# A change to a kernel

A Trainium2 kernel in raw Bass. Each change is traced through the code before it is run; then its result is given, and at the end why.

## The inputs

From the reference program:

~~~python
D_MODEL = 1024
BATCH = 1
SEQ = 256
DEPTH = 2
BLOCK = 128
HEAD_DIM = 64
N_HEADS_FOX = 16
N_HEADS_DIL = 16
WIDTH_FOX = N_HEADS_FOX * HEAD_DIM
WIDTH_DIL = N_HEADS_DIL * HEAD_DIM
DIL_PATTERNS = ((128, 1), (512, 4), (2048, 16))
N_HEADS_RET = 4
RET_QK_DIM = 256
RET_V_DIM = 512
RET_CHUNK = 128
ROT_BASE = 10000.0
EPS = 1e-6
NEG = -1e30
N_EVEN = (DEPTH + 1) // 2
N_ODD = DEPTH // 2
EVEN_IN = 4 * WIDTH_FOX + N_HEADS_FOX + 4 * WIDTH_DIL
EVEN_MIX = WIDTH_FOX + WIDTH_DIL
ODD_IN = 2 * N_HEADS_RET * RET_QK_DIM + 2 * N_HEADS_RET * RET_V_DIM
ODD_MIX = N_HEADS_RET * RET_V_DIM
f32 = jnp.float32
N_HEADS = 8
N_KV = 2
HPG = N_HEADS // N_KV
ATTN_W = N_HEADS * HEAD_DIM
KV_W = N_KV * HEAD_DIM
CONV_CH = D_MODEL - ATTN_W
CONV_W = 3
D_MIX = ATTN_W + CONV_CH
CMP_BLOCK = 32
CMP_STRIDE = 16
CMP_HIDDEN = 256
SEL_BLOCK = 64
SEL_TOPN = 16
WINDOW = 512
WIN_QBLOCK = 128
SEL_QCHUNK = 64
D_FF = 2816
N_EXPERTS = 8
TOP_K = 2
D_FF_EXPERT = 1408
N_DENSE = (DEPTH + 1) // 2
def setup_inputs(seed=0):
    out = dict(first_inputs(seed))
    for name, value in second_inputs(seed + 1).items():
        if name != "x":
            out[name + "_2"] = value
    return out
def setup_inputs(seed=0):
    import zlib
    import numpy as np
    out = dict(_drawn_inputs(seed))
    spreads = {}
    factors = {'even_norm': 4.29, 'cmp_pos_2': 4.638, 'cmp_b1_2': 8.0, 'cmp_b2_2': 8.0, 'odd_norm': 8.0}
    for name, (base, spread) in spreads.items():
        noise = np.random.default_rng([zlib.crc32(name.encode()), seed]).standard_normal(out[name].shape)
        drawn = base * np.exp(spread * noise) if base else spread * noise
        out[name] = jnp.asarray(drawn.astype(out[name].dtype))
    for name, factor in factors.items():
        out[name] = (out[name] * factor).astype(out[name].dtype)
    return out
~~~

## The kernel

This version passes the check below. Parts that the changes do not touch are left out, as marked.

~~~python
from contextlib import ExitStack
import numpy as np
import concourse.bass as bass
from concourse import mybir
P = 128
S = 256
NT = S // P
D = 1024
KD = D // P
SLOT = 2048
RING, RING_BEFORE = 3, 4
HD = 64
AHEAD = 3
HF = 16
RH, RQK, RV = 4, 256, 512
NH, NKV = 8, 2
NCMP = 15
CB, CS = 32, 16
DEPTH = 2
FT = 22
# ... lines 21 to 24 left out
SCALE = HD ** -0.5
ALPHA = (2 * DEPTH) ** 0.25
EPS, LN_EPS = 1e-6, 1e-5
# ... lines 28 to 31 left out
AX = mybir.AxisListType
EV_V, EV_G = (0, 20), (24, 28)
EV_OUT = 32
OD_V, OD_QK, OD_G, OD_OUT = 40, 48, 56, 64
L_IN = (72, 124)
I_KC, I_Q, I_KS, I_U, I_W1, I_C, I_B = 2, (1, 4), 3, (5, 7), (6, 8, 10, 11), (9, 12), (13, 14)
# ... lines 38 to 43 stand in the diff
PLACES_BEFORE = 2
PLACE = [s % PLACES_BEFORE for s in range(MOE)] + PAIR_PLACES * (PAIRS + 1)
def ring_of(s):
    return RING_BEFORE if s < MOE else RING
L_BANK = {I_U[0]: 2, I_U[1]: 1, I_C[0]: 2, I_C[1]: 1, I_B[0]: 2, I_B[1]: 1, **{m: 0 for m in I_W1}}
def bank_of(s):
    for a0 in L_IN:
        if s - a0 in L_BANK:
            return (a0 + L_BANK[s - a0]) % 3
    return s % 3
# ... lines 54 to 126 left out
class Ticks:
    def __init__(self, eng, sem):
        self.eng, self.sem, self.n = eng, sem, 0
    def __call__(self, ins):
        ins.then_inc(self.sem, 1)
        self.n += 1
    def sync(self):
        self.eng.wait_ge(self.sem, self.n)
def build(nc, a, out):
    ctx = ExitStack()
    with ctx:
        def sb(name, shape, dt=F32):
            return ctx.enter_context(nc.sbuf_tensor(name, shape, dt))
        def sem(name):
            return ctx.enter_context(nc.semaphore(name))
        raw = [sb(f"raw{j}", [P, SLOT]) for j in range(RING_BEFORE)]
        raw_end = nc.sbuf_base
        w_hi = [sb(f"w_hi{j}", [P, SLOT], F32R) for j in range(RING)]
# ... lines 145 to 151 stand in the diff
        x = sb("x", [P, NT, D])
        const = sb("const", [P, N_CONST])
        vec = sb("vec", [P, N_VEC])
        small = sb("small", [P, KD, 3, 2, 24], F32R)
        small_hi, small_lo = (small[:, :, :, j, :] for j in range(2))
        arena_at = nc.sbuf_base
        arena = sb("arena", [P, 8192])
        raw.append(nc.alloc_sbuf_tensor_at("raw_in_arena", [P, SLOT], F32, offset=arena_at + 4 * 4096))
        prob_at = nc.sbuf_base
        prob = sb("prob", [P, 2 * AHEAD, 384])
        o_room = sb("o_room", [P, 512])
        probT = sb("probT", [P, 2, 384])
        stat = sb("stat", [P, 2 * AHEAD, 6])
        tiny = sb("tiny", [P, 256])
        part_at = nc.sbuf_base
        part = sb("part", [P, 2, 512])
        fox_rows = nc.alloc_sbuf_tensor_at("fox_rows", [P, S], F32R, offset=part_at)
        fox_pick = sb("fox_pick", [P, HF], F32R)
        extra = sb("extra", [P, N_EXTRA])
# ... lines 171 to 178 left out
        end_rows = y_spare[1][:, :, :].rearrange("p a b -> p (a b)")[:, FT * P:FT * P + 2 * D]
# ... lines 180 to 214 left out
        g_ps = [ctx.enter_context(nc.psum_tensor(f"g_ps{j}", [P, 512], F32)) for j in range(3)]
        a_ps = [ctx.enter_context(nc.psum_tensor(f"a_ps{j}", [P, 512], F32)) for j in range(4)]
        o_ps = ctx.enter_context(nc.psum_tensor("o_ps", [P, 512], F32))
        zero_col = sb("zero_col", [P, 1])
# ... lines 219 to 228 left out
        t_hi, t_lo = (u.rearrange("p a b -> p (a b)")[:, FT * P:FT * P + NT * D].rearrange("p (a b) -> p a b", a=NT)
                      for u in (y_hi[:, :, :], y_lo[:, :, :]))
        ym_hi, ym_lo = (u.rearrange("p a b -> p (a b)")[:, 0:FT * P].rearrange("p (a b) -> p a b", a=FT)
                        for u in (y_hi[:, :, :], y_lo[:, :, :]))
        gate_of = extra[:, 448:450]
        row_of = sb("row_of", [P, 2], mybir.dt.int32)
# ... lines 235 to 242 left out
        loops = sb("loops", [1, 2], mybir.dt.int32)
# ... lines 244 to 246 left out
        def gate_view(s):
            flat = prob[:, :, :].rearrange("p a b -> p (a b)")
            return flat[:, (s % 3) * 512:(s % 3 + 1) * 512]
# ... lines 250 to 252 left out
        def gate_of_unit(u):
            return gate_view(u)[:, 0:S].rearrange("p (m c) -> p m c", m=2)
        def unit_half(u, which):
            return g_ps[u % 3][:, :].rearrange("p (m g c) -> p m g c", m=2, g=2)[:, :, which, :]
        ident = const[:, C_ID:C_ID + P]
        raw_in = [sem(f"raw_in{j}") for j in range(PLACES)]
        hi_done, lo_done = sem("hi_done"), sem("lo_done")
        used = sem("used")
        g_free = [sem(f"g_free{j}") for j in range(3)]
        ident_in, const_in, vec_in, small_in = sem("ident_in"), sem("const_in"), sem("vec_in"), sem("small_in")
        x_in = [sem("x_in0"), sem("x_in1")]
        extra_in, rows_in, w2_in = sem("extra_in"), sem("rows_in"), sem("w2_in")
        odd_gain_in = sem("odd_gain_in")
        small_hi_done, small_done = sem("small_hi_done"), sem("small_done")
        act_own, dve_own, pool_own = sem("act_own"), sem("dve_own"), sem("pool_own")
        root_in, root_done = sem("root_in"), sem("root_done")
# ... lines 269 to 275 stand in the diff
        tr_done, pv_done, o_free = (sem(n) for n in ("tr_done", "pv_done", "o_free"))
        pt_done = [sem("pt_even"), sem("pt_odd")]
        gate_done, y_made, y_split = sem("gate_done"), sem("y_made"), sem("y_split")
        y_last_hi = sem("y_last_hi")
        r_sc, r_dec, r_out, r_norm, r_tr, r_hi, r_lo = (
            sem("r_" + n) for n in ("sc", "dec", "out", "norm", "tr", "hi", "lo"))
# ... lines 282 to 302 left out
        g_nth = {s: sum(1 for r in g_slots if r < s and bank_of(r) == bank_of(s)) for s in g_slots}
# ... lines 304 to 311 left out
        def pairs_even(b):
            q_, k_, v_ = qkv[b]
            at_k, at_v = (8, 0) if b == 0 else (16, EV_V[1])
            def copied(s):
                return (g_free[bank_of(s)], g_nth[s] + 1)
            return [dict(q=[q_[b0:b0 + 64, p, :] for b0 in (0, 64)], k=[k_[b0:b0 + 64, p, :] for b0 in (0, 64)],
                         v=[[v_[t][:, HD * h:HD * h + HD] for t in range(NT)] for h in (2 * p, 2 * p + 1)],
                         mask="dil" if b else "causal", fox=None if b else 2 * p, gate=None, group=p,
                         first=True, last=True, k_ready=copied(at_k + p // 2),
                         v_ready=copied(at_v + p // 4 * 2 + 1 if b else p // 2)) for p in range(HF // 2)]
        def kv_turn(l):
            s = L_IN[l] + I_W1[-1]
            return bank_of(s), g_nth[s]
# ... lines 325 to 366 left out
        def _(sp):
            def load(s, to, turn=0):
                if LAST_THERE[to] is not None:
                    sp.wait_ge(lo_done, LAST_THERE[to] + 1 + turn)
# ... lines 371 to 407 left out
        def _(pool):
# ... lines 409 to 423 left out
            def split_y(made, count, src, at, n, turn=0):
# ... lines 425 to 427 left out
                pool.wait_ge(pool_own, own.n + FT * turn)
# ... lines 429 to 438 left out
            def load_rows(i):
                pool.dma_start(gain_of(i), a["rows"][i - 2, 0]).then_inc(rows_in, 16)
                for b in range(2):
                    pool.dma_start(bias_of(i, b), a["rows"][i - 2, 1][:, 512 * b:512 * b + 512]).then_inc(rows_in, 16)
            def load_both_rows(i):
                pool.dma_start(view(5120 if i == 2 else 4096, (2, D)),
                               a["rows"][i - 2].rearrange("a p d -> p a d")).then_inc(rows_in, 16)
# ... lines 446 to 466 left out
            for l in range(DEPTH):
# ... lines 468 to 489 left out
                else:
# ... lines 491 to 508 left out
                    pool.dma_start(end_rows.rearrange("p (a d) -> p a d", a=2),
                                   a["rows"][4].rearrange("a p d -> p a d")).then_inc(rows_in, 16)
# ... lines 511 to 517 left out
        def _(pe):
# ... lines 519 to 529 left out
            def keep_busy(n, j, free):
                pe.wait_ge(g_free[j], free)
# ... lines 532 to 536 left out
            def weights(s, shape):
                kw = dict(zip("kc", shape))
                return pick((w_hi[w_place(s)], w_lo[w_place(s)]), lambda t: t[:, :].rearrange("p (k c) -> p k c", **kw))
            def rows_slot(s, amid=None):
                pe.wait_ge(lo_done, s + 1)
                if g_nth[s] > 0:
                    pe.wait_ge(g_free[bank_of(s)], g_nth[s])
                w = weights(s, (KD, S))
                for m in range(2):
                    if m and amid:
                        amid()
                    for k in range(KD):
                        mm = parts_mm(g_ps[bank_of(s)][:, m * S:(m + 1) * S],
                                      pick(w, lambda t: t[:, k, m * P:(m + 1) * P]),
                                      pick(from_x, lambda t: t[:, k, :]), k == 0, k == KD - 1)
                mm.then_inc(used, 1)
# ... lines 553 to 562 left out
            def out_slot(s, order, n, rows_ready=None):
                pe.wait_ge(lo_done, s + n + 1)
# ... lines 565 to 567 left out
            def out_tail(i, s, order, first, second, ready):
                end = len(order) - 1
                for t, slots in enumerate((first, second)):
                    for n in slots:
                        pe.wait_ge(lo_done, s + n + 1)
# ... lines 573 to 580 left out
            def turn_rows_of(i, t, b):
                rows = z if i < 2 else x
# ... lines 583 to 596 left out
            def wide_free(s, t):
                if g_nth[s + t] > 0:
                    pe.wait_ge(g_free[bank_of(s + t)], g_nth[s + t])
            def wide_slot(s, half):
                pe.wait_ge(lo_done, s + half + 1)
# ... lines 602 to 606 left out
            def wide_part(i, s, half):
                def part_of(t, ks):
                    if t == 0 and ks[0] == 0:
                        pe.wait_ge(lo_done, s + half + 1)
# ... lines 611 to 618 left out
            def token_part(i, s):
                def part_of(t, ks):
                    if t == 0 and ks[0] == 0:
                        pe.wait_ge(lo_done, s + 1)
                        if g_nth[s] > 0:
                            pe.wait_ge(g_free[bank_of(s)], g_nth[s])
# ... lines 625 to 669 left out
            def attention(jobs, a0, outs_read, between, l_of=None):
                def scores(i, jb):
# ... lines 672 to 676 left out
                    if jb["mask"] == "cmp":
                        for t in range(NT):
                            for p in range(NH // 2):
                                at, g = (4 * t + p) * NCMP, p // 2
                                for h in range(2):
                                    rows = slice(64 * h, 64 * h + 64)
# ... lines 683 to 711 left out
                def values(i, jb):
# ... lines 713 to 718 left out
                    if jb["mask"] == "cmp":
                        two = cmp_banks(l_of)
                        for bank, count in two:
                            pe.wait_ge(g_free[bank], count)
# ... lines 723 to 745 left out
            def plain_half(s, half):
                w = weights(s, (KD, S))
                if s < 2:
                    pe.wait_ge((half_lo, lo_done)[half], s + 1)
                elif half == 0:
                    pe.wait_ge(lo_done, s + 1)
                if half == 0 and g_nth[s] > 0:
                    pe.wait_ge(g_free[bank_of(s)], g_nth[s])
# ... lines 754 to 821 left out
            for s in range(OD_QK, OD_QK + 8):
                rows_slot(s)
            wide_slot(OD_G, 0)
            pe.wait_ge(r_qk, 8)
            for h in range(RH):
# ... lines 827 to 838 left out
                sT, hv = prob[:, 4 + h % 2, :], slice(h * RV, (h + 1) * RV)
# ... lines 840 to 857 left out
                if n == 3:
                    pe.wait_ge(r_ev, 8)
                pe.wait_ge(r_lo, 2 * OUT_ODD[n][0] + 2)
                out_slot(OD_OUT, OUT_ODD, n)
                if n < 2:
                    turn_outputs(6 + n)
# ... lines 864 to 873 stand in the diff
                            for t in range(NT):
                                tr = turned(o_ps[:, j * S + t * P:j * S + (t + 1) * P], part[:, j, t * P:(t + 1) * P])
                        tr.then_inc(ff_tr, 1)
                def down(c, t, n):
                    w = weights(s0 + FT + c, (2, D))
                    for k in range(2):
                        mm = parts_mm(out_bank(t, n)[:, :],
                                      pick(from_y, lambda u: u[:, 2 * c + k, t * P:(t + 1) * P]),
                                      pick(w, lambda u: u[:, k, n * 512:(n + 1) * 512]), c == 0 and k == 0,
                                      c == FT // 2 - 1 and k == 1)
                    return mm
                tiles = [(t, n) for t in range(NT) for n in range(2)]
                tail = range(FT // 2 - FFN_TAIL, FT // 2)
                for c in range(FT // 2 - FFN_TAIL):
                    pe.wait_ge(lo_done, s0 + FT + c + 1)
                    pe.wait_ge(y_split, Y_FFN + 2 * c + 2)
                    for t, n in tiles:
                        mm = down(c, t, n)
                    mm.then_inc(used, 1)
                pe.wait_ge(y_split, Y_FFN + FT)
                for n in range(2):
                    for c in tail:
                        pe.wait_ge(lo_done, s0 + FT + c + 1)
# ... lines 897 to 908 left out
            for l in range(DEPTH):
                s0 = L_IN[l]
                token_parts = [token_part(2 + 2 * l, s0 + m) for m in (0, I_Q[0])]
# ... lines 912 to 915 left out
                rows_slot(s0 + I_KC)
                pe.wait_ge(q_copied, l + 1)
                for m in range(2):
                    for t in range(NT):
                        at = m * S + t * P
                        tr = turned(g_ps[bank_of(s0 + I_Q[0])][:, at:at + P], q_rows[:, t, m * P:(m + 1) * P])
                tr.then_inc(q_turned, 1)
                fold_rows(1 + l)
                for s in (s0 + I_KS, s0 + I_Q[1]):
                    rows_slot(s)
                def compress(kind, h):
                    s, j = s0 + I_W1[2 * kind + h], kv_turn(l)[0]
                    if kind == 0 and h == 0:
                        pe.wait_ge(xc_split, l + 1)
                        pe.wait_ge(g_free[j], kv_turn(l)[1])
                    pe.wait_ge(lo_done, s + 1)
                    wh, wl = weights(s, (KD, S))
                    for k in range(KD):
                        out_, row = slice(kind * S, (kind + 1) * S), 16 * kind + KD * h + k
                        pe.matmul(g_ps[j][0:60, out_], xs[:, row, :, :].rearrange("p b c -> p (b c)"), wh[:, k, :],
                                  start=kind == 0 and h == 0 and k == 0, stop=False, skip_group_check=True)
                        mm = pe.matmul(g_ps[j][0:30, out_], xs[:, row, 0, :], wl[:, k, :],
                                       start=False, stop=h == 1 and k == KD - 1, skip_group_check=True)
# ... lines 939 to 956 left out
                def between(i):
# ... lines 958 to 964 left out
                    if i == STEP_OUT[0]:
                        pe.wait_ge(mx_done, 2 * (A_L[l] + 9))
                        pe.wait_ge(lo_done, L_WO[l] + 1)
# ... lines 968 to 970 left out
                    if i == STEP_OUT[1]:
                        for h in range(2):
                            pe.wait_ge(pt_done[h], A_L[l] + 9)
                        pe.wait_ge(lo_done, L_WO[l] + 2)
# ... lines 975 to 1026 left out
            def gate_up(i, earlier):
                pe.wait_ge(m_xlo, (4 if earlier else 2) + 4 * i)
                for u in range(UNITS):
                    bank = g_ps[u % 3]
# ... lines 1031 to 1034 left out
                    for half in range(2):
                        s = MOE + 2 * u + half
                        pe.wait_ge(lo_done, s + 1 + 33 * i)
# ... lines 1038 to 1062 left out
            def down(i, last):
# ... lines 1064 to 1068 left out
                for c in range(UNITS - 2 if last else UNITS):
                    s = MOE + FT + c
                    pe.wait_ge(lo_done, s + 1 + 33 * i)
# ... lines 1072 to 1099 left out
                for n in range(2):
                    for c in (UNITS - 2, UNITS - 1):
                        pe.wait_ge(lo_done, MOE + FT + c + 1 + 33 * i)
# ... lines 1103 to 1121 left out
        def _(act):
# ... lines 1123 to 1131 left out
            def ahead(s, turn=0):
                if s < MOE - RING_BEFORE:
                    split_hi(s + RING_BEFORE, turn, s + RING_BEFORE)
                elif s >= MOE - RING:
                    split_hi(s + RING, turn, s + RING + 33 * turn)
            def copy_slot(s, dst):
                act.wait_ge(used, s + 1)
                src = g_ps[bank_of(s)][:, :].rearrange("p (a b) -> p a b", a=2)
                act.activation(dst, src, ACT.Copy).then_inc(g_free[bank_of(s)], 1)
# ... lines 1141 to 1146 left out
            def attention(jobs, a0, between, group_copy=None):
                def exps(i, h):
# ... lines 1149 to 1155 left out
                    for t, (at, keys) in enumerate(spans(jobs[i])):
                        pr = prob[:, slot, at:at + keys]
                        ins = act.activation(pr, pr, ACT.Exp, bias=stat[:, slot, t:t + 1], scale=-1.0,
                                             accum_out=stat[:, slot, 2 + t:3 + t])
                    ins.then_inc(ex_done, 1)
# ... lines 1161 to 1184 left out
            def even_slot(s, prepare=True):
# ... lines 1186 to 1188 left out
                if s >= EV_G[0]:
                    ins = act.activation(gate_even(s - EV_G[0]), g_ps[bank_of(s)][:, :], ACT.Silu)
                elif b and m >= 8:
                    if s % 2:
                        for t in range(NT):
                            r = s - 1 + t
                            ins = act.activation(qkv[1][2][t][:, (m - 8) // 2 * 512:(m - 8) // 2 * 512 + 512],
                                                 g_ps[bank_of(r)][:, :], ACT.Copy)
                            ins.then_inc(g_free[bank_of(r)], 1)
                    ahead(s)
                    return
                elif s - EV_V[b] in range(4):
                    for t in range(NT):
                        ins = act.activation(qkv[b][2][t][:, m % 4 * S:(m % 4 + 1) * S], src[:, t, :], ACT.Copy,
                                             scale=tiny[:, 228 + t:229 + t] if s < 4 else 1.0)
                else:
                    which = m // 4 - (1 if b == 0 else 0)
                    ins = act.activation(qkv[b][which][:, 2 * (m % 4):2 * (m % 4) + 2, :], src, ACT.Copy)
                ins.then_inc(g_free[bank_of(s)], 1)
# ... lines 1208 to 1227 left out
            for b in range(2):
                act.wait_ge(zT_made, 4 * b + 4)
                act.activation(x_hi[:, 4 * b:4 * b + 4, :], xT[:, 4 * b:4 * b + 4, :], ACT.Copy).then_inc(n_hi, 2)
# ... lines 1231 to 1250 left out
            for b in (0, 64):
                ins = act.activation(fox_rows[b:b + HF, :], a_ps[1][0:HF, 0:S], ACT.Copy, scale=-1.0 / SCALE)
            ins.then_inc(f_hi, 1)
# ... lines 1254 to 1267 left out
            for m in range(8):
                if m % 2:
                    act.wait_ge(used, OD_V + m + 1)
                    for t in range(NT):
                        j = bank_of(OD_V + m - 1 + t)
                        act.activation(rv[:, t, (m - 1) * S:(m + 1) * S], g_ps[j][:, :], ACT.Copy).then_inc(g_free[j], 1)
# ... lines 1274 to 1277 left out
            def gate_slot(u):
                act.wait_ge(used, OD_G + u + 1)
                for e in ((u - 1, u) if u % 2 else ()):
# ... lines 1281 to 1283 left out
                    act.activation(gate_view(s), g_ps[bank_of(s)][:, :], ACT.Silu).then_inc(g_free[bank_of(s)], 1)
# ... lines 1285 to 1316 left out
            for l in range(DEPTH):
                s0 = L_IN[l]
                j = bank_of(s0)
                act.wait_ge(used, s0 + 1)
                act.activation(sv[:, :, :, :].rearrange("p t b d -> p t (b d)"), g_ps[j][:, :].rearrange("p (a b) -> p a b", a=2),
                               ACT.Copy).then_inc(g_free[j], 1)
                j = bank_of(s0 + I_Q[0])
                act.wait_ge(used, s0 + I_Q[0] + 1)
                act.activation(q_rows, g_ps[j][:, :].rearrange("p (a b) -> p a b", a=2), ACT.Copy).then_inc(q_copied, 1)
# ... lines 1326 to 1330 left out
                act.activation(sq[:, 0:2, :], g_ps[j][:, :].rearrange("p (a b) -> p a b", a=2), ACT.Copy).then_inc(g_free[j], 1)
# ... lines 1332 to 1338 left out
                for g in range(NKV):
                    for d in range(2):
                        ins = act.activation(skd[64 * d:64 * d + 64, :, g, :],
                                             g_ps[bank_of(s)][64 * g:64 * g + 64, :].rearrange("p (a b) -> p a b", a=2),
                                             ACT.Copy)
                ins.then_inc(g_free[bank_of(s)], 1)
# ... lines 1345 to 1347 left out
                def gelus():
                    act.wait_ge(hid_turned, l + 1)
                    act.wait_ge(z_pad, 2 + l)
                    for kind in range(2):
                        for m in range(2):
                            b1 = V_B1 + 4 * l + 2 * kind + m
                            c = 2 * kind + m
                            src = g_ps[kv_turn(l)[0]][:, c * 64:c * 64 + 30]
                            if kind == 0:
                                act.activation(hid[:, 0, m, :], src, ACT.Gelu_apprx_tanh, bias=vec[:, b1:b1 + 1])
                            else:
                                src = src.rearrange("p (g c) -> p g c", g=2)
                                for g in range(NKV):
                                    ins = act.activation(hid_v[:, m, g, :, 0:NCMP],
                                                         src[:, g, :].unsqueeze(1).to_broadcast([P, 4, NCMP]),
                                                         ACT.Gelu_apprx_tanh, bias=vec[:, b1:b1 + 1])
                    ins.then_inc(hid_done, 1)
                def between(i):
                    if i == STEP_GELU:
                        gelus()
                    for m in L_STEPS.get(i, ()):
                        if m in I_U:
                            k = 2 * I_U.index(m)
                            copy_slot(s0 + m, cu[:, k:k + 2, :])
                            continue
                        if m == I_B[1]:
                            for j in range(2):
                                s = s0 + I_B[j]
                                act.wait_ge(g_free[bank_of(s)], g_nth[s] + 1)
                                act.activation(y_hi[:, 4 + 2 * j:6 + 2 * j, :],
                                               part[:, j, :].rearrange("p (a b) -> p a b", a=2), ACT.Copy).then_inc(c_hi, 1)
                        if m == I_W1[-1]:
                            act.wait_ge(used, s0 + m + 1)
                            act.activation(hid_rows, g_ps[kv_turn(l)[0]][0:60, :], ACT.Copy).then_inc(hid_copied, 1)
                        ahead(s0 + m)
# ... lines 1383 to 1394 left out
                        ahead(L_WO[l] + 2 + t)
                    if l:
                        act.wait_ge(n_h, 4 * i + 2 * t + 2)
                        act.activation(t_hi[:, t, :], x[:, t, :], ACT.Copy).then_inc(m_thi, 1)
                if l:
# ... lines 1400 to 1405 stand in the diff
                                       g_ps[bank_of(s)][:, :].rearrange("p (t g c) -> p t g c", t=2, g=2)[:, :, 0, :],
                                       ACT.Silu).then_inc(gate_done, 1)
                    else:
                        act.activation(gate_view(s)[:, 0:S], g_ps[bank_of(s)][:, 0:S], ACT.Silu).then_inc(gate_done, 1)
                if l == 0:
                    for m in range(2):
                        hidden(m)
# ... lines 1413 to 1424 stand in the diff
                    ahead(FFN_DOWN + 9)
                    hi_x(4, 1)
                    ahead(FFN_DOWN + 10)
                else:
                    def next_x(q, count, bank=o_ps):
                        act.wait_ge(m_x, count)
                        act.activation(x_hi[:, 2 * q:2 * q + 2, :], bank[:, :].rearrange("p (a b) -> p a b", a=2),
# ... lines 1432 to 1440 left out
                    def gate_up(i):
                        for u in range(UNITS):
# ... lines 1443 to 1447 left out
                            act.activation(gate_of_unit(u), unit_half(u, 0), ACT.Silu).then_inc(m_silu, 1)
                            ahead(s + 1, i)
                    def down(i, last):
                        for c in range(UNITS):
                            if c < 2:
                                y_high(UNITS - 2 + c, i)
                            if last and c == 4:
                                act.wait_ge(m_turn_sel, 1)
                                act.activation(back[:, :, :], o_ps[:, :].rearrange("p (a b) -> p a b", a=2), ACT.Copy)
                            if c == 6:
                                high_out(0, i, last)
                            if not (last and c >= 8):
                                ahead(MOE + FT + c, i)
                            if c in GATHER and not last:
                                q = GATHER.index(c)
                                next_x(q, 5 + q + 4 * i)
                        high_out(1, i, last)
                    def high_out(e, i, last=False):
                        ends_alone = last and e == 1
                        if not ends_alone:
                            act.wait_ge(used, MOE + FT + (6 if e == 0 else 11) + 33 * i)
                        act.wait_ge(m_back, 1 + i)
                        for n in range(2):
                            if ends_alone and n == 0:
                                act.wait_ge(m_first, 1)
                            elif ends_alone:
                                act.wait_ge(used, MOE + FT + 11 + 33 * i)
                            act.activation((o_hi if last else o_rows)[:, e, n * 512:(n + 1) * 512], a_ps[2 * e + n][:, :], ACT.Copy,
# ... lines 1476 to 1488 left out
        def _(dve):
            own = Ticks(dve, dve_own)
            def split_lo(s, turn, slot):
# ... lines 1492 to 1496 left out
                dve.tensor_tensor(w_lo[w_place(s)][:, :], raw[PLACE[s]][:, :], w_hi[w_place(s)][:, :].bitcast(F32),
                                  ALU.subtract).then_inc(lo_done, 1)
            def ahead(s, turn=0):
                if s < MOE - RING_BEFORE:
                    split_lo(s + RING_BEFORE, turn, s + RING_BEFORE)
                elif s >= MOE - RING:
                    split_lo(s + RING, turn, s + RING + 33 * turn)
# ... lines 1504 to 1528 left out
            def ready(i, t):
# ... lines 1530 to 1532 left out
                if i < 2:
                    ins = dve.tensor_scalar(a_, squares[0], squares[1], EPS, ALU.add, ALU.add)
                else:
# ... lines 1536 to 1539 left out
                    if i == 2:
                        ins = dve.scalar_tensor_tensor(a_, tiny[:, 248 + t:249 + t], LN_EPS, var, ALU.mult, ALU.add)
                    else:
                        ins = dve.tensor_scalar(a_, var, LN_EPS, None, ALU.add)
                ins.then_inc(root_in, 1)
# ... lines 1545 to 1553 left out
            def finish(i, t):
# ... lines 1555 to 1557 left out
                for b in range(2):
                    if i < 2:
                        ins = dve.scalar_tensor_tensor(z[:, t, cols(b)], x[:, t, cols(b)], y, gain_of(i)[:, cols(b)],
                                                       ALU.mult, ALU.mult)
                    else:
                        ins = dve.scalar_tensor_tensor(x[:, t, cols(b)], x[:, t, cols(b)], y, bias_of(i, b),
                                                       ALU.mult, ALU.add)
                    ins.then_inc(n_h, 1)
            def low_half(i, t, b):
# ... lines 1567 to 1569 left out
                dve.tensor_tensor(x_lo[part_x], out_bank(t, b)[:, :].rearrange("p (a b) -> p a b", a=4),
                                  x_hi[part_x].bitcast(F32), ALU.subtract).then_inc(n_lo, 1)
# ... lines 1572 to 1745 left out
            def attention(jobs, a0, group_out, between, before={}):
# ... lines 1747 to 1765 left out
                def largest(i, jb):
# ... lines 1767 to 1771 left out
                    for h in range(2):
# ... lines 1773 to 1775 left out
                        for t, (at, keys) in enumerate(spans(jb)):
                            ins = dve.tensor_tensor_reduce(prob[:, slot, at:at + keys], a_ps[h][:, at:at + keys],
                                                           table[:, at:at + keys], -SCALE, 3e38, ALU.add, ALU.min,
                                                           stat[:, slot, t:t + 1])
                        ins.then_inc(mx_done, 1)
                def inverse_sums(i, jb):
# ... lines 1782 to 1792 left out
                    for h in range(2):
                        for t, (at, keys) in enumerate(spans(jb)):
                            pr = prob[:, slots.start + h, at:at + keys]
                            ins = dve.tensor_scalar(pr, pr, stat[:, slots.start + h, 4 + t:5 + t], None, ALU.mult)
                    ins.then_inc(p_done, 1)
# ... lines 1798 to 1821 left out
            for b in range(2):
# ... lines 1823 to 1828 left out
                dve.tensor_tensor(w_lo[0][:, half], raw[0][:, half], w_hi[0][:, half].bitcast(F32),
                                  ALU.subtract).then_inc((half_lo, lo_done)[b], 1)
            for b in range(2):
                half = slice(b * SLOT // 2, (b + 1) * SLOT // 2)
                dve.wait_ge((half_hi, hi_done)[b], 2)
                dve.tensor_tensor(w_lo[1][:, half], raw[1][:, half], w_hi[1][:, half].bitcast(F32),
                                  ALU.subtract).then_inc((half_lo, lo_done)[b], 1)
# ... lines 1836 to 1880 left out
            for b in (0, 64):
                ins = dve.scalar_tensor_tensor(fox_rows[b + 32:b + 32 + HF, :], a_ps[1][0:HF, 0:S], -1.0 / SCALE,
                                               fox_rows[b:b + HF, :].bitcast(F32), ALU.mult, ALU.subtract)
            ins.then_inc(f_c8, 1)
            for s in range(8, 12):
                ahead(s)
            def even_y(u, o):
                s = EV_G[0] + u
                dve.wait_ge(g_free[bank_of(s)], g_nth[s] + 1)
# ... lines 1890 to 1918 left out
            for s in range(OD_QK, OD_QK + 8):
# ... lines 1920 to 1925 left out
                dve.tensor_tensor(ss, ps, sin, ALU.mult).then_inc(g_free[j], 1)
                own.sync()
                dve.wait_ge(g_free[j], g_nth[s] + 1)
# ... lines 1929 to 1938 left out
            def gate_slot(u):
                s = OD_G + u
                dve.wait_ge(r_norm, u // 2 + 1)
                dve.wait_ge(g_free[bank_of(s)], g_nth[s] + 1)
                dst = rv[:, u % 2, u // 2 * RV:(u // 2 + 1) * RV]
                dve.tensor_tensor(dst, dst, gate_view(s), ALU.mult).then_inc(r_y, 1)
# ... lines 1945 to 1949 left out
            for h in range(RH):
# ... lines 1951 to 1955 left out
                for t in range(NT):
                    ins = dve.tensor_scalar(rv[:, t, h * RV:(h + 1) * RV], a_ps[1 + t][:, :],
                                            tiny[:, 192 + 2 * t:193 + 2 * t], y[:, t:t + 1], ALU.subtract, ALU.mult)
                ins.then_inc(r_norm, 1)
# ... lines 1960 to 1972 left out
            for l in range(DEPTH):
                s0 = L_IN[l]
                for m in (0, I_Q[0]):
                    ahead(s0 + m)
                def blocks(s):
                    ps = g_ps[bank_of(s)][:, :].rearrange("p (a b) -> p a b", a=2)
                    dve.wait_ge(used, s + 1)
                    for g in range(NKV):
                        for par in range(2):
                            to = slice(64 * par, 64 * par + 64)
                            for half in range(2):
# ... lines 1984 to 1987 left out
                                ins = dve.tensor_tensor(xc[to, :, ks, g * NCMP:(g + 1) * NCMP], src,
                                                        pos[:, :, ks].unsqueeze(3).to_broadcast([64, 2, 8, NCMP]), ALU.add)
                            ins.then_inc(xc_made, 1)
                    dve.wait_ge(xc_made, 4 * (l + 1))
                    dve.tensor_scalar(tiny[:, 250:251], tiny[:, 192:193], 0.0, None, ALU.mult).then_inc(g_free[bank_of(s)], 1)
# ... lines 1993 to 2003 left out
                def gated_input(s, ps, k):
                    dve.wait_ge(used, s + 1)
                    u = s0 + I_U[k // 2]
                    dve.wait_ge(g_free[bank_of(u)], g_nth[u] + 1)
                    dve.tensor_tensor(cz[:, k:k + 2, 2:2 + S], ps, cu[:, k:k + 2, :], ALU.mult).then_inc(g_free[bank_of(s)], 1)
                    dve.wait_ge(g_free[bank_of(s)], g_nth[s] + 1)
                def taps(k):
                    yp = part[:, k // 2, :].rearrange("p (a b) -> p a b", a=2)
# ... lines 2012 to 2020 left out
                def gated_taps(s, ps, k):
                    yp = part[:, k // 2, :].rearrange("p (a b) -> p a b", a=2)
                    dve.wait_ge(used, s + 1)
                    dve.tensor_tensor(yp, yp, ps, ALU.mult).then_inc(g_free[bank_of(s)], 1)
                def between(i):
                    for m in L_STEPS.get(i, ()):
                        s = s0 + m
                        ps = g_ps[bank_of(s)][:, :].rearrange("p (a b) -> p a b", a=2)
# ... lines 2029 to 2046 left out
                def keys_and_values():
                    j, _ = kv_turn(l)
                    dve.wait_ge(kv_full, l + 1)
                    dve.tensor_scalar(kc2[:, :], g_ps[j][:, 0:30], vec[:, V_B2K + l:V_B2K + l + 1], None,
                                      ALU.add).then_inc(kc_done, 1)
                    for h in range(4):
                        rows = slice(32 * h, 32 * h + 32)
                        ins = dve.tensor_tensor(
                            vcb[rows, :, h // 2, HD * (h % 2):HD * (h % 2) + HD],
                            g_ps[j][rows, 128:256].rearrange("p (a b) -> p a b", a=2),
                            vec[rows, V_B2V + 64 * l:V_B2V + 64 * (l + 1)].unsqueeze(1).to_broadcast([32, 2, HD]), ALU.add)
                    ins.then_inc(g_free[j], 1)
# ... lines 2059 to 2063 left out
                banks = [g_ps[b] for b, _ in cmp_banks(l)]
                for j in range(2):
                    two = soT[:, 2 * j:2 * j + 2, :]
                    dve.tensor_tensor(two, banks[j][:, :].rearrange("p (a b) -> p a b", a=2), two, ALU.add).then_inc(s_sum, 1)
                for j in range(2):
                    dve.wait_ge(s_hi, 2 * l + j + 1)
                    dve.tensor_tensor(y_lo[:, 2 * j:2 * j + 2, :], soT[:, 2 * j:2 * j + 2, :],
                                      y_hi[:, 2 * j:2 * j + 2, :].bitcast(F32), ALU.subtract).then_inc(s_lo, 1)
                i = 3 + 2 * l
# ... lines 2073 to 2083 stand in the diff
                                          g_ps[j][:, :].rearrange("p (t g c) -> p t g c", t=2, g=2)[:, :, 1, :],
                                          ALU.mult).then_inc(g_free[j], 1)
                    else:
                        dve.tensor_tensor(yp, gate_view(s)[:, 0:S], g_ps[j][:, S:2 * S], ALU.mult).then_inc(g_free[j], 1)
                if l == 0:
                    for m in range(2):
                        hidden(m)
                    for m in range(2):
                        ahead(FFN_IN + m)
                    for m in range(2, FT):
                        if m == 2:
# ... lines 2095 to 2100 stand in the diff
                        ahead(s)
                    scaled_norm(4, FFN_DOWN + 8, [(o_full, O_FULL[4] + j + 1) for j in range(3)] + [(used, FFN_DOWN + 11)])
                    continue
                router()
                select(slice(0, 2), None)
                round_counts()
                ahead(L_WO[1] + 2)
                def next_x(q, count, bank=o_ps):
                    dve.wait_ge(m_xhi, count)
                    dve.tensor_tensor(x_lo[:, 2 * q:2 * q + 2, :], bank[:, :].rearrange("p (a b) -> p a b", a=2),
                                      x_hi[:, 2 * q:2 * q + 2, :].bitcast(F32), ALU.subtract).then_inc(m_xlo, 1)
# ... lines 2112 to 2142 left out
                def down(i, last):
                    for c in range(UNITS):
                        if c < 2:
                            y_low(UNITS - 2 + c, i)
                        if c == 0 and not last:
                            dve.wait_ge(m_tr, 1 + i)
                            select(bass.ds(2 * i + 2, 2), 1 + i)
                        if last and c == 6:
# ... lines 2151 to 2296 left out
~~~

## The check

Each version is built for the chip and then run in the instruction-level simulator with its race detector on. The run must end, and the outputs must be finite and agree with the reference within bounds. A version can fail by a data race, a semaphore race, a deadlock, NaN or inf, wrong values, a read of memory that it has not written, or a refusal by the build. The simulator fills memory that was never written with NaN and refuses most reads of bytes that still belong to an earlier tile. The race detector takes semaphore waits and drains, with what follows from them, as order. Queue order serves between TensorE's matmuls and transposes, except in the row-tile case below; on another engine it does not order a compute instruction's write after an earlier compute instruction's read, whatever the distance. It also counts as data races, when nothing orders them, two engines on one PSUM bank and 32-partition quadrant, reads included; two matmuls from different row tiles of one tiling mode into one bank and quadrant; and two Pool instructions in which different Q7 cores both read or both write the same 16 partitions, the cores being counted from each operand's start partition. A wait on an engine's compute instruction covers its earlier compute instructions. Most reads of SBUF or PSUM bytes last written under another tensor's name are refused, padding included.

## Change 1, to the kernel above

~~~diff
--- before.py
+++ after.py
@@ -38,6 +38,7 @@
 L_WO = (87, 139)
 FFN_IN, FFN_DOWN = 91, 113
 MOE = 143
+FF_WIDE = range(2, FT - 2)
 N_SLOTS = MOE + PAIRS * 33
 PLACES = 5
 PAIR_PLACES = [0, 1, 2, 3, 4] * 5 + [0, 1, 2, 3] * 2
@@ -145,7 +146,8 @@
         w_lo = [sb(f"w_lo{j}", [P, SLOT], F32R) for j in range(RING)]
         for group, j in ((w_hi, 2), (w_lo, 3)):
             group.append(nc.alloc_sbuf_tensor_at(f"w_in_raw{j}", [P, SLOT], F32R, offset=raw_end - 4 * SLOT * (RING_BEFORE - j)))
-        x_hi, x_lo = sb("x_hi", [P, KD, S], F32R), sb("x_lo", [P, KD, S], F32R)
+        x_two = sb("x_two", [P, 2, KD, S], F32R)
+        x_hi, x_lo = x_two[:, 0, :, :], x_two[:, 1, :, :]
         y_at = nc.sbuf_base
         y_hi, y_lo = sb("y_hi", [P, FT, S], F32R), sb("y_lo", [P, FT, S], F32R)
         y_spare = [nc.alloc_sbuf_tensor_at(f"y_spare{j}", [P, FT, S], F32, offset=y_at + 4 * FT * S * j) for j in range(2)]
@@ -269,7 +271,7 @@
         xT_in = [sem("xT_in0"), sem("xT_in1")]
         u_hi, u_lo, half_hi, half_lo, zT_made = (sem(n) for n in ("u_hi", "u_lo", "half_hi", "half_lo", "zT_made"))
         n_h, n_tr, n_hi, n_lo, o_full = sem("n_h"), sem("n_tr"), sem("n_hi"), sem("n_lo"), sem("o_full")
-        ff_tr, ff_hi = sem("ff_tr"), sem("ff_hi")
+        ff_tr, ff_hi, ff_sum = sem("ff_tr"), sem("ff_hi"), sem("ff_sum")
         narrow_full = sem("narrow_full")
         f_in, f_exp, f_ln, f_log, f_cum, f_hi, f_c8 = (sem("f_" + n) for n in ("in", "exp", "ln", "log", "cum", "hi", "c8"))
         sc_full, mx_done, ex_done, p_done = (sem(n) for n in ("sc_full", "mx_done", "ex_done", "p_done"))
@@ -864,10 +866,25 @@
             pe.wait_ge(r_lo, 8)
             tail = range(8 - OD_TAIL, 8)
             out_tail(2, OD_OUT, OUT_ODD, tail, tail, lambda n: None)
+            def both_slot(s, m):
+                pe.wait_ge(lo_done, s + 1)
+                pe.wait_ge(g_free[bank_of(s)], g_nth[s])
+                hi, lo = weights(s, (KD, S))
+                for which, bank in enumerate((g_ps[bank_of(s)], a_ps[m % 4])):
+                    rows = slice(which * P, (which + 1) * P)
+                    for k in range(KD):
+                        pe.matmul(bank[:, :].rearrange("p (a c) -> p a c", a=2), hi[:, k, rows], x_two[:, :, k, :],
+                                  start=k == 0, stop=False, skip_group_check=True)
+                        mm = pe.matmul(bank[:, 0:S], lo[:, k, rows], x_hi[:, k, :],
+                                       start=False, stop=k == KD - 1, skip_group_check=True)
+                mm.then_inc(used, 1)
             def feed_forward(s0):
                 begin(3, token_part(3, s0), token_part(3, s0 + 1))
                 for m in range(2, FT):
-                    rows_slot(s0 + m)
+                    if m in FF_WIDE:
+                        both_slot(s0 + m, m)
+                    else:
+                        rows_slot(s0 + m)
                     if m == 2:
                         for j in range(2):
                             pe.wait_ge(g_free[(s0 + j) % 3], g_nth[s0 + j] + 1)
@@ -1400,6 +1417,10 @@
                     ahead(L_WO[l] + 3)
                 def hidden(m):
                     s = FFN_IN + m
+                    if m in FF_WIDE:
+                        act.wait_ge(ff_sum, m - FF_WIDE.start + 1)
+                        act.activation(gate_view(s)[:, 0:S], gate_view(s)[:, 0:S], ACT.Silu).then_inc(gate_done, 1)
+                        return
                     act.wait_ge(used, s + 1)
                     if m < 2:
                         act.activation(gate_view(s)[:, 0:S].rearrange("p (t c) -> p t c", t=2),
@@ -1413,12 +1434,15 @@
                     for m in range(2):
                         ahead(FFN_IN + m)
                     for m in range(2, FT):
-                        hidden(m)
+                        if m in FF_WIDE:
+                            ahead(FFN_IN + m)
                         if m == 2:
                             act.wait_ge(ff_tr, 1)
                             act.activation(y_hi[:, 0:2, :], o_ps[:, :].rearrange("p (a b) -> p a b", a=2),
                                            ACT.Copy).then_inc(ff_hi, 1)
-                        ahead(FFN_IN + m)
+                        hidden(m)
+                        if m not in FF_WIDE:
+                            ahead(FFN_IN + m)
                     for s in range(FFN_DOWN, FFN_DOWN + 9):
                         ahead(s)
                     hi_x(4, 0)
@@ -2073,11 +2097,24 @@
                 ahead(L_WO[l])
                 scaled_norm(i, L_WO[l] + 1, [(o_full, O_FULL[i] + 1), (o_full, O_FULL[i] + 2),
                                              (used, L_WO[l] + 3), (used, L_WO[l] + 4)])
+                def sums(m):
+                    s = FFN_IN + m
+                    dve.wait_ge(used, s + 1)
+                    for which, bank in enumerate((g_ps[bank_of(s)], a_ps[m % 4])):
+                        ins = dve.tensor_reduce(gate_view(s)[:, which * S:(which + 1) * S],
+                                                bank[:, :].rearrange("p (a c) -> p c a", a=2), AX.X, ALU.add)
+                        if which == 0:
+                            ins.then_inc(ff_sum, 1)
+                        else:
+                            own(ins)
                 def hidden(m):
                     s = FFN_IN + m
                     j, yp = s % 3, part[:, m % 2, 0:S]
                     dve.wait_ge(gate_done, m + 1)
                     dve.wait_ge(y_split, Y_FFN + m - 1)
+                    if m in FF_WIDE:
+                        dve.tensor_tensor(yp, gate_view(s)[:, 0:S], gate_view(s)[:, S:2 * S], ALU.mult).then_inc(g_free[j], 1)
+                        return
                     if m < 2:
                         dve.tensor_tensor(yp.rearrange("p (t c) -> p t c", t=2),
                                           gate_view(s)[:, 0:S].rearrange("p (t c) -> p t c", t=2),
@@ -2095,6 +2132,12 @@
                             dve.wait_ge(ff_hi, 1)
                             dve.tensor_tensor(y_lo[:, 0:2, :], o_ps[:, :].rearrange("p (a b) -> p a b", a=2),
                                               y_hi[:, 0:2, :].bitcast(F32), ALU.subtract).then_inc(y_split, 2)
+                        if m in FF_WIDE:
+                            sums(m)
+                            ahead(FFN_IN + m)
+                            own.sync()
+                            hidden(m)
+                            continue
                         hidden(m)
                         ahead(FFN_IN + m)
                     for s in range(FFN_DOWN, FFN_DOWN + 8):
~~~

### Trace

**Step 1. The hunks.**
- `FF_WIDE = range(2, FT - 2)`: m = 2..19, slots 93..110.
- `x_two` [P, 2, 8, 256] F32R replaces two tensors. `x_hi` and `x_lo` become views of it, with the same bytes in total.
- New semaphore `ff_sum`.
- PE: `both_slot` writes `g_ps[bank_of(s)]` and `a_ps[m % 4]`, 512 columns each, waits `lo_done` and `g_free`, and increments `used`.
- ACT `hidden`: for wide m, Silu in place on `gate_view`, after `ff_sum`.
- ACT loop: `ahead` moves before `hidden` for wide m.
- DVE `sums(m)` reduces both banks into `gate_view`. `hidden` then multiplies from SBUF and increments `g_free`.
- DVE loop: `sums`, `ahead`, `own.sync`, `hidden`, `continue`.

**Step 2. Arithmetic and operands of `both_slot`.** For each k, `hi[:, k, rows]` is the 128-column stationary operand, and `x_two[:, :, k, :]` moves 2 × 256 = 512 columns into one 2 KiB bank. Columns 0:256 get hi·x_hi and columns 256:512 get hi·x_lo; the second matmul adds lo·x_hi to 0:256. Is accumulation right? `start=k == 0` falls on a matmul that covers the whole bank, and nothing else opens a group there. The reduction over `"p (a c) -> p c a"` adds columns c and 256+c. That gives the three products, the same split as the three parts of the old slot. The moving limit of 512 and the one-bank output hold. `tensor_reduce` takes one PSUM input and writes fp32 to SBUF, which is legal.

**Step 3. Bytes of `x_two`.** All former writers, such as the `activation(x_hi[:, 4 * b:4 * b + 4, :], ...)`, now write through views of `x_two`, so the name read by `both_slot` is the name written. At m = 2, are all of x_hi and x_lo written? `begin(3, ...)` runs slots 91 and 92 over both token halves first, and these consume every k of x. Its body is left out, but those products need the same halves. The printed code raises no objection.

**Step 4. `gate_view` hand-over.** `sums(m)` writes [0:256], then increments `ff_sum`; ACT waits for `m - 1`, which is 1 at m = 2 and 18 at m = 19. ACT rewrites [0:256] while DVE's second reduce writes [256:512], so the ranges are disjoint. DVE `hidden` waits `gate_done >= m + 1`; ACT has given 2 for m = 0, 1 and one for each later m, so the count is exact. The second half is covered by `own(ins)` and `own.sync()`.

Can `sums(m)` overwrite the view before `hidden(m-3)` has read it? `sums(m)` waits `used >= s + 1`, and `both_slot(m)` had waited `g_free[bank_of(s)]` for m-3, which is incremented by that very multiply. Closed by the `g_free[j], 1` on the multiply. For m = 20 and 21, ACT waits `used`, and `rows_slot` carries the same wait.

**Step 5. Deadlock.** DVE at m does `sums`, then `ahead` (split_lo of s+4, which needs ACT's split_hi of s+4), then `hidden`, which waits for ACT's Silu. ACT at m does `ahead` first, then `hidden`, which waits `ff_sum`. So ACT's split precedes DVE's need of it, and `ff_sum` precedes the Silu. At m = 2, ACT waits `ff_tr` after `ahead(93)`; PE gives `ff_tr` after `both_slot(2)` and after the `g_free` of m = 0 and 1, which DVE gives before its m = 2 turn. DVE then waits `ff_hi`, which ACT gives before `hidden(2)`. No cycle appears.

**Step 6. `a_ps` from one wide slot to the next.** `both_slot(m)` writes `a_ps[m % 4]`, last read by `sums(m-4)`. Its own wait reaches DVE's `hidden(m-3)`, which comes after `sums(m-4)` on DVE, and a wait on an engine's compute instruction covers its earlier compute instructions. At m = 6, `a_ps[2]` is read in `sums(2)` and the wait covers `hidden(3)`. That order stands.

The first trips, m = 2..5, overwrite banks that earlier held turned rows, read by `low_half` from `out_bank`. The token parts multiply the results of those reads, so PE has met their completion.

**Step 7. `a_ps` after the last wide slot.** Which write follows `sums(16)`..`sums(19)`, on `a_ps[0]`..`a_ps[3]`? `down(c, t, n)` writes `out_bank(t, n)`, four banks. The definition of `out_bank` is left out. The printed code narrows it: `down` takes no `g_free` wait while `hidden(20)` and `hidden(21)` still read `g_ps`, so those three banks are excluded. Of the five others, MoE's `down` results are read at `a_ps[2 * e + n]`, and the output steps inside attention wait `mx_done` and `pt_done`, matching the score and probability banks. The four `a_ps` banks are the indicated reading.

PE's waits between `both_slot(19)` and the first `down`:
- `rows_slot` m = 20, s = 111, bank 0: `g_free` of slot 108, m = 17; `lo_done >= 112`, split during m = 16.
- `rows_slot` m = 21, s = 112, bank 1: `g_free` of slot 109, m = 18; `lo_done >= 113`, split during m = 17.
- `down` c = 0: `lo_done >= s0 + FT + 1` = 114. Slot 113 is split in `ahead(109)`, at m = 18.
- `y_split >= Y_FFN + 2`, which concerns m = 0 and 1 only.

DVE's order is `sums(18)`, `ahead(109)`, `hidden(18)`, `sums(19)`, `ahead(110)`. The furthest point reached by any PE wait is `hidden(18)`. The bank-2 release by `hidden(19)` has no later waiter before `down`, since slot 113 is a down slot.

**Step 8. Consequence.** `sums(19)` reads `a_ps[19 % 4]` = `a_ps[3]` in its second reduce. `down(0, 1, 1)` begins with `start` on that bank, with only `hidden(18)` known to be done. No semaphore orders this read before that write. The 48-matmul slots 20 and 21 lie between them on PE, but their duration is not an order to the detector. The PSUM page of the Trainium skill also states that the hardware does not arbitrate TensorE against VectorE on one bank and quadrant. Banks 0..2 are safe: `sums(16)`..`sums(18)` precede `hidden(18)`. In the old code `a_ps` was untouched in this loop, so `down` needed no such wait.

**Step 9. Remaining places.** `part[:, m % 2, 0:S]` keeps its `y_split` wait. For m = 20 and 21 the old path remains whole. `ff_sum` has one incrementer and growing thresholds, so no semaphore race is seen.

**Step 10. Forecast.** The arithmetic, hand-overs and waits hold through m = 19. The first fault expected is the unordered pair of the `sums(19)` read of `a_ps[3]` and the first `down` write there. It rests on `out_bank` including `a_ps[3]`, which the printed uses strongly indicate. A data race is forecast.

Verdict before the run: it fails with a data race (chance of passing: 14 in 100).

### Result

The version failed with a data race.

~~~text
PsumBankConflict: PSUM bank conflict (core 0): PE WRITE(a_ps3) and the earlier DVE READ(a_ps3) both use PSUM bank 6, partitions 0-31, and nothing orders them: the earlier instruction is DVE instruction #813 and engine PE is only synchronized with DVE instructions through #811.
Prior Instruction I-12160 : DVE TensorReduce out=[dt.float32@prob_set+1280:[[2304, 128], [1, 256]]] in=[dt.float32@a_ps3_set:[[512, 128], [1, 256], [256, 2]]] op=AluOpType.add axis=AxisListType.X  update:S[dve_own]++1
Current Instruction I-6386 :  PE Matmult out=[dt.float32@a_ps3_set:[[512, 128], [1, 512]]] in=[dt.float32r@w_hi1_set+512:[[2048, 128], [1, 512]], dt.float32r@y_hi_set+128:[[5632, 128], [1, 128]]] start_tensor_calc=True stop_tensor_calc=False tile_size=(128, 128) tile_position=(0, 0) 
~~~

## Trying a fix

Step 8 found this fault: DVE #813, the `TensorReduce` reading `a_ps3`, is the second reduce of `sums(19)`. PE's order ends at #811, `hidden(18)`, when `down(0, 1, 1)` writes PSUM bank 6. PE must wait for slot 110's `g_free` release.

~~~diff
--- before.py
+++ after.py
@@ -902,4 +902,6 @@
                 tiles = [(t, n) for t in range(NT) for n in range(2)]
                 tail = range(FT // 2 - FFN_TAIL, FT // 2)
+                wide_end = s0 + FF_WIDE[-1]
+                pe.wait_ge(g_free[bank_of(wide_end)], g_nth[wide_end] + 1)
                 for c in range(FT // 2 - FFN_TAIL):
                     pe.wait_ge(lo_done, s0 + FT + c + 1)
~~~

The wait reaches the multiply of `hidden(19)`, which follows both reduces of `sums(19)` on DVE, so all four `a_ps` banks are free before `down`. The release needs no down product, so no cycle is expected. `g_nth[110] + 1` counts exactly that release, and bank 2's next one belongs to a later slot. The remaining risk is a later fault hidden by this one, in the left-out end of the layer or in values. Chance of passing: 88 in 100.

The patched version passed the check.

The run bears out the step's reading, and the patch cures the fault: every access of `down` to `a_ps` now follows the reads of `sums(19)`; the patched version was not run on a chip. The wait covers `sums(19)` through the multiply of `hidden(19)`, so it also orders that multiply before `down`, though the bank is free once the second reduce ends. So PE need not wait for that release, as the try says it must: a wait that reaches the second reduce is enough. The try's expectation of no cycle rested also on the left-out lines that raise `y_split` for the wide slots, since `hidden(19)` waits for them; the passing run confirms it. The wide slots stay.

## Why change 1 failed

The check's rule decides: two engines on one PSUM bank and quadrant need an order, and time spent in other slots gives none. Before the change the loop over `hidden` left the `a_ps` banks alone, so the last release of a `g_ps` bank needed no waiter before `down`. A chip is exposed if the accesses overlap: by the PSUM page of the Trainium skill, colliding reads mostly return wrong data.

The trace in hindsight. The forecast of a data race was right. Steps 7 and 8 decided it.

Step 7 is false in "while `hidden(20)` and `hidden(21)` still read `g_ps`, so those three banks are excluded": slots 111 and 112 use banks 0 and 1, so they exclude two. Bank 2 was read by `hidden(19)` in the earlier code, again without a PE wait before `down`, so the exclusion itself survives.

`out_bank` was left out and inferred in step 7; the run settles the bank that decides. Step 3 rested on the left-out `begin` body, step 6 on left-out turning code, and step 2's three parts of the old slot and step 8's 48 matmuls on the left-out `parts_mm`.

To carry over. When a loop begins to use PSUM banks that a later phase also uses, check that the later phase's accesses are ordered after the last access that another engine makes in the loop to each shared bank and quadrant: a bank release that gates the next iterations may leave the final one without a waiter.
